# A change to a kernel

A Trainium2 kernel in raw Bass. Each change is traced through the code before it is run; then its result is given, and at the end why.

## The inputs

From the reference program:

~~~python
D_MODEL = 2048
BATCH = 1
SEQ = 256
DEPTH = 1
HEAD_DIM = 128
MIX_WIDTH = D_MODEL
A_WIDTH = MIX_WIDTH // 2
B_WIDTH = MIX_WIDTH - A_WIDTH
A_HEADS = A_WIDTH // HEAD_DIM
B_SUB_DIM = HEAD_DIM // 2
B_HEADS = B_WIDTH // (2 * B_SUB_DIM)
B_VDIM = 2 * B_SUB_DIM
IN_WIDTH = 3 * A_WIDTH + 3 * B_WIDTH
D_FF = 5632
ROPE_THETA = 500000.0
ROPE_FRACTION = 4
DILATED_PATTERNS = ((128, 1), (512, 4), (2048, 16))
Q_BLOCK = 128
EPS = 1e-6
kernel_name = "hybrid_dilated_diff_macaron_block"
_drawn_inputs = setup_inputs
def setup_inputs(seed: int = 0) -> dict:
    key = jax.random.key(seed)
    ks = jax.random.split(key, 20)
    f32 = jnp.float32
    def nrm(k, shape, scale):
        return jax.random.normal(k, shape, f32) * scale
    def gain(k, shape):
        return 1.0 + 0.02 * jax.random.normal(k, shape, f32)
    return {
        "x": jax.random.normal(ks[0], (BATCH, SEQ, D_MODEL), f32),
        "ffn1_norm": gain(ks[1], (DEPTH, D_MODEL)),
        "ffn1_w_in": nrm(ks[2], (DEPTH, D_MODEL, 2 * D_FF), D_MODEL ** -0.5),
        "ffn1_w_out": nrm(ks[3], (DEPTH, D_FF, D_MODEL), D_FF ** -0.5),
        "mix_norm": gain(ks[4], (DEPTH, D_MODEL)),
        "w_in": nrm(ks[5], (DEPTH, D_MODEL, IN_WIDTH), D_MODEL ** -0.5),
        "a_q_norm": gain(ks[6], (DEPTH, HEAD_DIM)),
        "a_k_norm": gain(ks[7], (DEPTH, HEAD_DIM)),
        "b_q_norm": gain(ks[8], (DEPTH, B_SUB_DIM)),
        "b_k_norm": gain(ks[9], (DEPTH, B_SUB_DIM)),
        "lambda_q1": nrm(ks[10], (DEPTH, B_SUB_DIM), 0.1),
        "lambda_k1": nrm(ks[11], (DEPTH, B_SUB_DIM), 0.1),
        "lambda_q2": nrm(ks[12], (DEPTH, B_SUB_DIM), 0.1),
        "lambda_k2": nrm(ks[13], (DEPTH, B_SUB_DIM), 0.1),
        "a_out_norm": gain(ks[14], (DEPTH, HEAD_DIM)),
        "b_out_norm": gain(ks[15], (DEPTH, B_VDIM)),
        "w_out": nrm(ks[16], (DEPTH, MIX_WIDTH, D_MODEL), MIX_WIDTH ** -0.5),
        "ffn2_norm": gain(ks[17], (DEPTH, D_MODEL)),
        "ffn2_w_in": nrm(ks[18], (DEPTH, D_MODEL, 2 * D_FF), D_MODEL ** -0.5),
        "ffn2_w_out": nrm(ks[19], (DEPTH, D_FF, D_MODEL), D_FF ** -0.5),
    }
def setup_inputs(seed=0):
    import zlib
    import numpy as np
    out = dict(_drawn_inputs(seed))
    spreads = {}
    factors = {'ffn1_norm': 4.724,
     'a_q_norm': 5.378,
     'a_k_norm': 5.477,
     'b_q_norm': 6.316,
     'b_k_norm': 5.483,
     'lambda_q1': 200.0,
     'a_out_norm': 99.676,
     'b_out_norm': 123.568,
     'ffn2_norm': 26.12,
     'lambda_q2': 59.568,
     'lambda_k2': 26.12}
    for name, (base, spread) in spreads.items():
        noise = np.random.default_rng([zlib.crc32(name.encode()), seed]).standard_normal(out[name].shape)
        drawn = base * np.exp(spread * noise) if base else spread * noise
        out[name] = __import__('jax').numpy.asarray(drawn.astype(out[name].dtype))
    for name, factor in factors.items():
        out[name] = (out[name] * factor).astype(out[name].dtype)
    return out
~~~

## The kernel

This version passes the check below. Parts that the changes do not touch are left out, as marked.

~~~python
from contextlib import ExitStack
import numpy as np
import concourse.bass as bass
from concourse import mybir
ALU = mybir.AluOpType
ACT = mybir.ActivationFunctionType
F32 = mybir.dt.float32
F32R = mybir.dt.float32r
I32 = mybir.dt.int32
AX_X = mybir.AxisListType.X
P = 128
SEQ = 256
TT = SEQ // P
D = 2048
FF = 5632
HD = 128
SUB = 64
NC = 512
KT = 4
KD = D // P
KF = FF // P
EPS = 1e-6
ROPE_THETA = 500000.0
PATTERNS = ((128, 1), (512, 4), (2048, 16))
SCALE_A = HD ** -0.5
SCALE_B = SUB ** -0.5
LAMBDA_INIT = 0.8 - 0.6 * float(np.exp(-0.3 * 0))
MASKED = -1e30
ROOT_MAGIC = 0x5F3759DF
RAW = 4
RING = 4
UK = 2
PARTS_D = [KT] * (KD // KT)
PARTS_F = [KT] * 8 + [3] * 4
assert sum(PARTS_F) == KF and len(PARTS_F) % RAW == 0
UNITS_D, UNITS_F = 2 * len(PARTS_D), 2 * len(PARTS_F)
FFN_ITERS = FF // NC
HEADS_C = NC // HD
GROUP_AT = (2, 3, 0, 1)
GROUPS = len(GROUP_AT)
IN_UNITS = 20
IN_PIECES = ((0, 0), (0, 1), (0, 2), (0, 3), (1, 3), (1, 0), (1, 1), (1, 2))
IN_FREED = (2, 4, 6, 11, 13, 15, 17, 20)
IN_RAW = ((0, 0, 2), (0, 2, 2), (1, 0, 2), (1, 2, 2), (2, 0, 2), (2, 2, 2),
          (3, 0, 2), (3, 0, 2), (3, 2, 2), (3, 0, 2), (3, 2, 2), (4, 2, 2), (4, 0, 2),
          (5, 0, 2), (5, 2, 2), (6, 0, 2), (6, 2, 2), (7, 0, 2), (7, 2, 1), (7, 3, 1))
P1, P5, P2, P6, P4, P3, P7 = range(6, 13)
SUM_OF = {P5: 1, P7: 2, P6: 3, P4: 4}
assert len(IN_RAW) == IN_UNITS and IN_UNITS % RING == 0
B_GROUPS = 2
HEADS = GROUPS * HEADS_C
B_HEADS = B_GROUPS * HEADS_C
SEG = 3 * len(PARTS_D)
N_IN, N_OUT, N_QKV, N_PROJ = FFN_ITERS * 8, 4 * len(PARTS_F), GROUPS * SEG, 4 * len(PARTS_D)
PROJ_ORDER = [(c, j) for j in range(3) for c in (0, 1)] + [(2, 0), (2, 1), (2, 2), (0, 3), (1, 3), (2, 3)] + [(3, j) for j in range(4)]
PROJ_BANK = (0, 1, 2, 1)
PIECE = np.cumsum([0, N_IN, N_OUT, N_QKV, N_PROJ, N_IN, N_OUT]).tolist()
UNIT = np.cumsum([0, FFN_ITERS * IN_UNITS, 2 * N_OUT, 2 * N_QKV, 2 * N_PROJ, FFN_ITERS * IN_UNITS, 2 * N_OUT]).tolist()
READS = np.cumsum([[0, 0, 0], [FFN_ITERS, 0, 0], [2, 2, 0], [6, 6, 0], [1, 2, 1], [FFN_ITERS, 0, 0], [2, 2, 0]], axis=0).tolist()
IN1, OUT1, QKV, PROJ, IN2, OUT2 = range(6)
ROWS = np.cumsum([0, 4, FFN_ITERS, 4, 4, 4, FFN_ITERS]).tolist()
R_NORM1, R_FFN1, R_NORMX, R_MIX, R_NORM2, R_FFN2 = range(6)
TAIL = (0, 1, 1, 1, 1, 1, 2, 1, 1, 1, 1, 1, 1, 1, 2)
assert len(TAIL) == SEG + 3 and sum(TAIL) <= 2 * PROJ_ORDER.index((0, 3))
assert sum(TAIL[:SEG - 1]) <= 2 * PROJ_ORDER.index((2, 0))
XG_TURN = {21: 0, 24: 1, 27: 2}
XG_UPDATE = {23: 0, 25: 1, 27: 2, 35: 3}
XG_SQUARE = {24: 0, 26: 1, 29: 2}
# ... lines 69 to 79 left out
    return np.ascontiguousarray(np.concatenate(parts, axis=1))
N_CONST = P + TT * SEQ + 2 * TT * 16 + 2 * TT * 8
def hybrid_layer_kernel(nc, x, ffn1_norm, ffn1_w_in, ffn1_w_out, mix_norm, w_in, a_q_norm, a_k_norm, b_q_norm,
# ... lines 83 to 86 left out
    def tiled(w):
        return w[0].rearrange("(c p) n -> p c n", p=P)
    with ExitStack() as ctx:
        def sb(name, shape, dt=F32, stack=ctx):
            return stack.enter_context(nc.sbuf_tensor(name, shape, dt))
        def sem(name):
            return ctx.enter_context(nc.semaphore(name))
        x_sb = sb("x_sb", [P, TT, D])
        rows = sb("rows", [P, 2, TT, NC])
# ... lines 96 to 99 left out
        h_hi = sb("h_hi", [P, KD, SEQ], F32R)
        h_lo = sb("h_lo", [P, KD, SEQ], F32R)
# ... lines 102 to 107 left out
        sumsq = sb("sumsq", [P, TT, 4])
        rstd = sb("rstd", [P, TT])
        lam = sb("lam", [P, 4])
        root = sb("root", [P, 48])
        with ExitStack() as hidden:
            act_hi = sb("act_hi", [P, KF, SEQ], F32R, hidden)
            act_lo = sb("act_lo", [P, KF, SEQ], F32R, hidden)
# ... lines 115 to 137 left out
        acc = [ctx.enter_context(nc.psum_tensor(f"acc{i}", [P, TT, NC], F32)) for i in range(2)]
        turn = [ctx.enter_context(nc.psum_tensor(f"turn{i}", [P, TT * NC], F32)) for i in range(2)]
# ... lines 140 to 151 left out
        for half in (16, 8):
# ... lines 153 to 161 left out
        raw_landed = [sem(f"raw_landed{i}") for i in range(RAW)]
        hi_ready = sem("hi_ready")
        lo_ready = sem("lo_ready")
        units_used = sem("units_used")
        bank_free = [sem(f"bank_free{i}") for i in range(3)]
        rows_ready = sem("rows_ready")
        rows_turned = sem("rows_turned")
        turn_hi = sem("turn_hi")
        turn_split = sem("turn_split")
# ... lines 171 to 177 left out
        s_ready = sem("s_ready")
        sum_ready = sem("sum_ready")
        partial_copied = sem("partial_copied")
        partial_added = sem("partial_added")
        up_ready = sem("up_ready")
        gated = sem("gated")
# ... lines 184 to 205 left out
        def wait_read(eng, stage, q):
            b, before = place(stage, q)
            eng.wait_ge(bank_free[b], READS[stage][b] + before + 1)
# ... lines 209 to 214 left out
        def tail():
            return [(SEG * (GROUPS - 1) + i, sum(TAIL[:i]), count) for i, count in enumerate(TAIL)]
        xg_at = [1, 0, 1, 0]
        block = ctx.enter_context(nc.Block())
        @block.sync
        def _(sp):
            def load(src, col, k0, count, slot, freed=None):
                if freed is not None:
                    sp.wait_ge(lo_ready, freed)
                sp.dma_start(w_raw[:, slot % RAW, 0:count, :],
                             src[:, k0:k0 + count, bass.ds(col, NC)]).then_inc(raw_landed[slot % RAW], 16)
            def load_chunk(src, col, parts, stage, p0, first=0):
                for j in range(first, len(parts)):
                    load(src, col, sum(parts[:j]), parts[j], j, 2 * (p0 + j - RAW + 1) + UNIT[stage])
            def load_in(src, s_in, i, first=0):
                for n in range(first, len(IN_PIECES)):
                    half, piece = IN_PIECES[n]
                    if n >= RAW:
                        freed = i * IN_UNITS + (UNIT[s_in] + IN_FREED[n - RAW])
                    elif isinstance(i, int) and i == 0:
                        freed = UNIT[s_in] + 2 * (n - RAW + 1)
                    else:
                        freed = i * IN_UNITS + (UNIT[s_in] - IN_UNITS + IN_FREED[n + RAW])
                    load(src, i * NC + half * FF, piece * KT, KT, n, freed)
            def ffn(w1, w2, s_in, s_out, gain):
                gate_up = tiled(w1)
                if s_in == IN2:
                    load_in(gate_up, s_in, 0)
                with sp.Fori(1, FFN_ITERS) as i:
                    load_in(gate_up, s_in, i)
                down = tiled(w2)
                for j in range(RAW):
                    load(down, 0, sum(PARTS_F[:j]), PARTS_F[j], j, UNIT[s_out] - IN_UNITS + IN_FREED[j + RAW])
                if gain is not None:
                    sp.wait_ge(units_used, UNIT[s_out] - IN_UNITS + P7 + 1)
                    sp.dma_start(gain_row[:, :], gain.to_broadcast([P, D])).then_inc(gain_landed, 16)
                load_chunk(down, 0, PARTS_F, s_out, 0, RAW)
                with sp.Fori(1, 4) as n:
                    load_chunk(down, n * NC, PARTS_F, s_out, n * len(PARTS_F))
# ... lines 254 to 264 left out
                sp.dma_start(dst, gain.to_broadcast([P, gain.shape[1]])).then_inc(const_landed, 16)
            for n, vec in enumerate((lambda_q1, lambda_k1, lambda_q2, lambda_k2)):
                sp.dma_start(lam_in[:, n, :], vec.to_broadcast([P, SUB])).then_inc(const_landed, 16)
            load_in(gate_up1, IN1, 0, RAW)
            ffn(ffn1_w_in, ffn1_w_out, IN1, OUT1, mix_norm)
            qkv_w = tiled(w_in)
            for g in range(GROUPS):
# ... lines 272 to 286 left out
        def _(pe):
# ... lines 288 to 298 left out
            def chunk(parts, u0, vs, lhs, bank, split=None):
                for v in vs:
                    if split is not None and v % 2 == 0:
                        pe.wait_ge(turn_split, split + v // 2 + 1)
                    k0, count = unit_k(parts, v)
                    unit(u0 + v, v % RING, k0, count, lhs, bank, v == 0, v == 2 * len(parts) - 1)
            def bank_wait(stage, b, uses):
                if not isinstance(uses, int) or READS[stage][b] + uses:
                    pe.wait_ge(bank_free[b], uses + READS[stage][b])
            def turn_rows(r, buf, split, pair=None):
                pair = buf if pair is None else pair
                pe.wait_ge(rows_ready, r + 1)
                if split is not None:
                    pe.wait_ge(turn_split, split)
                for k in range(4):
                    for t in range(TT):
                        mm = nc.tensor.transpose(turn4[pair][:, k, t * P:(t + 1) * P],
                                                 rows[:, buf, t, k * P:(k + 1) * P], ident)
                mm.then_inc(rows_turned, 1)
            h, act = (h_hi, h_lo), (act_hi, act_lo)
            def in_unit(u0, v, k0, count, bank, start, stop):
                unit(u0 + v, v % RING, k0, count, h, bank, start, stop)
            def form(u0, v, lhs, o, start, stop):
                pe.wait_ge(lo_ready, u0 + v + 1)
                hi, lo = lhs
                for kk in range(UK):
                    nc.tensor.matmul(o, hi[:, kk, :], w_hi[:, v % RING, kk, :], start=start and kk == 0, stop=False)
                    nc.tensor.matmul(o, hi[:, kk, :], w_lo[:, v % RING, kk, :], start=False, stop=False)
                    mm = nc.tensor.matmul(o, lo[:, kk, :], w_hi[:, v % RING, kk, :], start=False,
                                          stop=stop and kk == UK - 1)
                mm.then_inc(units_used, 1)
            def block_of(k0, t):
                return tuple(a[:, k0:k0 + UK, t * P:(t + 1) * P] for a in h)
            def sum_of(n):
                return s_hi[:, n - 1], s_lo[:, n - 1]
            def hidden(s_in, i, r0, n, first):
                u0 = i * IN_UNITS + UNIT[s_in]
                bank_wait(s_in, 0, i)
                for v in range(4):
                    if first and v % 2 == 0:
                        pe.wait_ge(turn_split, r0 - 4 + v // 2 + 1)
                    in_unit(u0, v, 2 * v, UK, 0, v == 0, False)
                    if first and s_in == IN1 and v == 0:
                        turn_rows(r0 - 2, xg_at[2], r0 - 3)
                turn_rows(i + (r0 - 1), 0, i + (r0 - 1))
                if first:
                    pe.wait_ge(turn_split, r0 - 1)
                for v in range(4, 6):
                    in_unit(u0, v, 2 * v, UK, 0, False, False)
                if first:
                    pe.wait_ge(turn_split, r0)
                    if s_in == IN2:
                        pe.wait_ge(bank_free[2], READS[s_in][2])
                if n or not first:
                    pe.wait_ge(partial_copied, i * 3 + 3 * FFN_ITERS * n)
                form(u0, P1, block_of(KD - 4, 0), partial[0], True, True)
                if first:
                    pe.wait_ge(s_ready, n + 1)
                if n or not first:
                    pe.wait_ge(partial_added, i + FFN_ITERS * n)
                form(u0, P5, sum_of(1), partial[1], True, True)
                form(u0, P2, block_of(KD - 2, 0), banks[0][:, 0, :], False, True)
                pe.wait_ge(partial_copied, i * 3 + (3 * FFN_ITERS * n + 1))
                form(u0, P6, sum_of(2), partial[0], True, True)
                form(u0, P4, block_of(KD - 2, 1), banks[0][:, 1, :], False, True)
                if first:
                    bank_wait(s_in, 1, 0)
                else:
                    pe.wait_ge(rows_ready, i + r0)
                form(u0, P3, sum_of(4), banks[1][:, 0, :], True, False)
                pe.wait_ge(partial_copied, i * 3 + (3 * FFN_ITERS * n + 2))
                form(u0, P7, sum_of(3), partial[0], True, True)
                for v in range(P7 + 1, IN_UNITS):
                    k0 = 2 * (v - P7 - 1) if v < IN_UNITS - 1 else KD - 5
                    count = IN_RAW[v][2]
                    pe.wait_ge(lo_ready, u0 + v + 1)
                    for kk in range(count):
                        for t in range(TT):
                            hi, lo = (a[:, k0 + kk, t * P:(t + 1) * P] for a in h)
                            o = banks[1][:, t, :]
                            begun = t == 0 or v > P7 + 1 or kk > 0
                            nc.tensor.matmul(o, hi, w_hi[:, v % RING, kk, :], start=not begun, stop=False)
                            nc.tensor.matmul(o, hi, w_lo[:, v % RING, kk, :], start=False, stop=False)
                            mm = nc.tensor.matmul(o, lo, w_hi[:, v % RING, kk, :], start=False,
                                                  stop=v == IN_UNITS - 1 and kk == count - 1)
                    mm.then_inc(units_used, 1)
            def down(s_out, i, r0, turns):
                for b in range(2):
                    u0 = i * (2 * UNITS_F) + UNIT[s_out] + b * UNITS_F
                    bank_wait(s_out, b, i)
                    chunk(PARTS_F, u0, range(4), act, b)
                    if b < turns:
                        r = i * 2 + (r0 + FFN_ITERS - 1 + b)
                        turn_rows(r, b, r - b)
                    chunk(PARTS_F, u0, range(4, 20), act, b)
                    pe.wait_ge(turn_split, r0 + FFN_ITERS)
                    chunk(PARTS_F, u0, range(20, UNITS_F), act, b)
            def ffn(s_in, s_out, r0, n, final):
                hidden(s_in, 0, r0, n, True)
                with pe.Fori(1, FFN_ITERS) as i:
                    hidden(s_in, i, r0, n, False)
                if final:
                    down(s_out, 0, r0, 1)
                    down(s_out, 1, r0, 0)
                else:
                    with pe.Fori(0, 2) as i:
                        down(s_out, i, r0, 2)
# ... lines 406 to 508 left out
        def _(act):
            def split_hi(stage, first, last, parts):
                for v in range(first, last):
                    u = UNIT[stage] + v
                    count = unit_k(parts, v % (2 * len(parts)))[1]
                    act.wait_ge(raw_landed[v // 2 % RAW], (PIECE[stage] // RAW + v // 2 // RAW + 1) * 16)
                    if u >= RING:
                        act.wait_ge(units_used, u - RING + 1)
                    k0 = v % 2 * UK
                    nc.scalar.activation(w_hi[:, v % RING, 0:count, :], w_raw[:, v // 2 % RAW, k0:k0 + count, :],
                                         ACT.Copy).then_inc(hi_ready, 1)
            def split_in_hi(s_in, i, n, first, last):
                for v in range(first, last):
                    later, w = divmod(v, IN_UNITS)
                    piece, k0, count = IN_RAW[w]
                    if w in SUM_OF:
                        act.wait_ge(sum_ready, i * 4 + (4 * FFN_ITERS * n + SUM_OF[w]))
                    else:
                        act.wait_ge(raw_landed[piece % RAW],
                                    i * 32 + (PIECE[s_in] // RAW + 2 * later + piece // RAW + 1) * 16)
                    if not isinstance(i, int) or UNIT[s_in] + v >= RING:
                        act.wait_ge(units_used, i * IN_UNITS + (UNIT[s_in] + v - RING + 1))
                    nc.scalar.activation(w_hi[:, v % RING, 0:count, :], w_raw[:, piece % RAW, k0:k0 + count, :],
                                         ACT.Copy).then_inc(hi_ready, 1)
            def turn_split_hi(r, dst, k, pair):
                act.wait_ge(rows_turned, r + 1)
                nc.scalar.activation(dst[:, bass.ds(k, 4), :], turn4[pair], ACT.Copy).then_inc(turn_hi, 1)
            def square_x(n, c):
                for t in range(TT):
                    before = 2 * (4 * n + c) + t
                    if before:
                        act.wait_ge(x_squared, before)
                    nc.scalar.activation(dump[:, :], x_sb[:, t, c * NC:(c + 1) * NC],
                                         ACT.Square, accum_out=sumsq[:, t, c:c + 1]).then_inc(x_squared, 1)
            def copy_partial(s_in, i):
                act.wait_ge(units_used, i * IN_UNITS + (UNIT[s_in] + P1 + 1))
                nc.scalar.activation(rows[:, 0, 0, :], partial[0], ACT.Copy).then_inc(partial_copied, 1)
            def silu(s_in, i):
                act.wait_ge(bank_free[0], i + (READS[s_in][0] + 1))
                for t in range(TT):
                    s = nc.scalar.activation(rows[:, 0, t, :], rows[:, 0, t, :], ACT.Silu, scale=rstd[:, t:t + 1])
                s.then_inc(gated, 1)
            def hidden(s_in, i, n):
                split_in_hi(s_in, i, n, 8, 10)
                copy_partial(s_in, i)
                split_in_hi(s_in, i, n, 10, 18)
                silu(s_in, i)
                split_in_hi(s_in, i, n, 18, 24)
            def ffn(s_in, s_out, r0, n, updated, final):
                split_in_hi(s_in, 0, n, 4, 6)
                updated()
                square_x(2 * n, 3)
                split_in_hi(s_in, 0, n, 6, 7)
                act.wait_ge(rows_turned, r0)
                nc.scalar.activation(rows[:, 1, 0, :].rearrange("p (k s) -> p k s", s=SEQ), turn4[0][:, 0:UK, :],
                                     ACT.Copy).then_inc(half_copied, 1)
                turn_split_hi(r0 - 1, h_hi, 12, 0)
                act.wait_ge(s_raw_ready, n + 1)
                nc.scalar.activation(s_hi[:, :, :, :].rearrange("p f k s -> p (f k s)"),
                                     rows[:, 0, :, :].rearrange("p t n -> p (t n)"), ACT.Copy).then_inc(s_hi_ready, 1)
                split_in_hi(s_in, 0, n, 7, 8)
                act.wait_ge(s_ready, n + 1)
                act.wait_ge(rstd_ready, 2 * n + 1)
                hidden(s_in, 0, n)
                with act.Fori(1, FFN_ITERS) as i:
                    split_in_hi(s_in, i, n, 4, 8)
                    turn_split_hi(i + (r0 - 1), act_hi, i * 4 - 4, 0)
                    hidden(s_in, i, n)
                for c in range(4):
                    first = c * UNITS_F
                    split_hi(s_out, first + 4, first + 6, PARTS_F)
                    if c and not final:
                        wait_read(act, s_out, c - 1)
                        square_x(2 * n + 1, c - 1)
                    split_hi(s_out, first + 6, first + 8, PARTS_F)
                    r = r0 + FFN_ITERS - 1 + c
                    if c == 0:
                        turn_split_hi(r, act_hi, KF - 4, 0)
                    elif not final:
                        turn_split_hi(r, h_hi, 4 * (c - 1), xg_at[c - 1])
                    last = first + UNITS_F if final and c == 3 else first + UNITS_F + 4
                    split_hi(s_out, first + 8, last, PARTS_F)
# ... lines 591 to 666 left out
            act.dma_start(cst[:, 0:P], consts[:, 0:P]).then_inc(ident_landed, 16)
            for c in range(2):
                turn_split_hi(ROWS[R_NORM1] + c, h_hi, 4 * c, xg_at[c])
                split_in_hi(IN1, 0, 0, c, c + 1)
            for c in range(2):
                act.wait_ge(x_landed[c], 32)
                square_x(0, c)
            split_in_hi(IN1, 0, 0, 2, 3)
            turn_split_hi(ROWS[R_NORM1] + 2, h_hi, 8, xg_at[2])
            split_in_hi(IN1, 0, 0, 3, 4)
            act.wait_ge(x_landed[2], 32)
            square_x(0, 2)
            ffn(IN1, OUT1, ROWS[R_FFN1], 0, lambda: act.wait_ge(x_landed[3], 32), False)
# ... lines 680 to 712 left out
        def _(dve):
            chain = [0]
            def link(ins):
                chain[0] += 1
                ins.then_inc(dve_chain, 1)
                dve.wait_ge(dve_chain, chain[0])
            def split_lo(stage, first, last, parts):
                for v in range(first, last):
                    count = unit_k(parts, v % (2 * len(parts)))[1]
                    dve.wait_ge(hi_ready, UNIT[stage] + v + 1)
                    k0 = v % 2 * UK
                    nc.vector.tensor_tensor(w_lo[:, v % RING, 0:count, :], w_raw[:, v // 2 % RAW, k0:k0 + count, :],
                                            w_hi[:, v % RING, 0:count, :].bitcast(F32),
                                            ALU.subtract).then_inc(lo_ready, 1)
            def split_in_lo(s_in, i, first, last):
                for v in range(first, last):
                    piece, k0, count = IN_RAW[v % IN_UNITS]
                    dve.wait_ge(hi_ready, i * IN_UNITS + (UNIT[s_in] + v + 1))
                    nc.vector.tensor_tensor(w_lo[:, v % RING, 0:count, :], w_raw[:, piece % RAW, k0:k0 + count, :],
                                            w_hi[:, v % RING, 0:count, :].bitcast(F32),
                                            ALU.subtract).then_inc(lo_ready, 1)
            def weight_sum(o, a, b, op):
                nc.vector.tensor_tensor(o, a, b, op).then_inc(sum_ready, 1)
            def turn_split_lo(r, dst_hi, dst_lo, k, pair):
                dve.wait_ge(turn_hi, r + 1)
                nc.vector.tensor_tensor(dst_lo[:, bass.ds(k, 4), :], turn4[pair],
                                        dst_hi[:, bass.ds(k, 4), :].bitcast(F32),
                                        ALU.subtract).then_inc(turn_split, 1)
# ... lines 741 to 755 left out
            def norm_factor(n):
                dve.wait_ge(x_squared, 8 * (n + 1))
                link(nc.vector.tensor_reduce(rstd[:, :], sumsq[:, :, :], AX_X, ALU.add))
                inverse_root(rstd[:, :], rstd[:, :], D, rstd_ready, n + 1)
# ... lines 760 to 765 left out
                                        ALU.mult).then_inc(rows_ready, 1)
            def add(o, psum, other):
                return nc.vector.tensor_tensor(o, psum, other, ALU.add)
            def hidden(s_in, i, n, turned):
                g_0, g_1 = (w_raw[:, 3, k:k + UK, :] for k in (0, UK))
                u_0, u_1 = (w_raw[:, 0, k:k + UK, :] for k in (0, UK))
                sums = i * 4 + 4 * FFN_ITERS * n
                copies = i * 3 + 3 * FFN_ITERS * n
                split_in_lo(s_in, i, 4, 7)
                dve.wait_ge(raw_landed[0], i * 32 + (PIECE[s_in] // RAW + 2) * 16)
                weight_sum(g_0, u_0, g_0, ALU.subtract)
                weight_sum(u_0, u_1, u_0, ALU.subtract)
                turned()
                split_in_lo(s_in, i, 7, 8)
                weight_sum(g_0, u_1, g_0, ALU.subtract)
                split_in_lo(s_in, i, 8, 9)
                dve.wait_ge(sum_ready, sums + 3)
                weight_sum(g_1, g_1, g_0, ALU.subtract)
                split_in_lo(s_in, i, 9, 13)
                dve.wait_ge(units_used, i * IN_UNITS + (UNIT[s_in] + P6 + 1))
                dve.wait_ge(partial_copied, copies + 1)
                add(rows[:, 1, 0, :], partial[0], rows[:, 0, 0, :]).then_inc(partial_copied, 1)
                split_in_lo(s_in, i, 13, 16)
                dve.wait_ge(units_used, i * IN_UNITS + (UNIT[s_in] + P7 + 1))
                dve.wait_ge(partial_copied, copies + 2)
                add(rows[:, 0, 1, :], partial[0], rows[:, 1, 0, :]).then_inc(partial_copied, 1)
                add(rows[:, 1, 0, :], partial[1], rows[:, 1, 0, :])
                split_in_lo(s_in, i, 16, 17)
                dve.wait_ge(partial_copied, copies + 3)
                add(rows[:, 1, 1, :], partial[1], rows[:, 0, 1, :]).then_inc(partial_added, 1)
                dve.wait_ge(partial_added, i + (FFN_ITERS * n + 1))
                add(rows[:, 0, :, :], acc[0][:, :, :], rows[:, 0, :, :]).then_inc(bank_free[0], 1)
                split_in_lo(s_in, i, 17, 24)
                dve.wait_ge(units_used, i * IN_UNITS + (UNIT[s_in] + IN_UNITS))
                add(rows[:, 1, :, :], acc[1][:, :, :], rows[:, 1, :, :]).then_inc(up_ready, 1)
                dve.wait_ge(up_ready, i + (FFN_ITERS * n + 1))
                dve.wait_ge(gated, i + (FFN_ITERS * n + 1))
                for t in range(TT):
                    s = nc.vector.scalar_tensor_tensor(rows[:, 0, t, :], rows[:, 1, t, :], rstd[:, t:t + 1],
                                                       rows[:, 0, t, :], ALU.mult, ALU.mult)
                s.then_inc(rows_ready, 1)
            def activation_sums(n, r):
                x_1 = rows[:, 1, 0, :].rearrange("p (k s) -> p k s", s=SEQ)
                a_11, a_21 = x_1[:, :, 0:P], x_1[:, :, P:2 * P]
                a_12, a_22 = turn4[0][:, UK:2 * UK, 0:P], turn4[0][:, UK:2 * UK, P:2 * P]
                sums = rows[:, 0, :, :].rearrange("p t (g k s) -> p (t g) k s", g=2, k=UK)
                dve.wait_ge(half_copied, n + 1)
                dve.wait_ge(turn_hi, r)
                link(nc.vector.tensor_tensor(sums[:, 0], a_22, a_21, ALU.add))
                nc.vector.tensor_tensor(sums[:, 2], a_11, a_21, ALU.subtract)
                link(nc.vector.tensor_tensor(sums[:, 1], sums[:, 0], a_11, ALU.subtract))
                nc.vector.tensor_tensor(sums[:, 3], a_12, sums[:, 1], ALU.subtract).then_inc(s_raw_ready, 1)
            def split_sums(n):
                dve.wait_ge(s_hi_ready, n + 1)
                nc.vector.tensor_tensor(s_lo[:, :, :, :].rearrange("p f k s -> p (f k s)"),
                                        rows[:, 0, :, :].rearrange("p t n -> p (t n)"),
                                        s_hi[:, :, :, :].rearrange("p f k s -> p (f k s)").bitcast(F32),
                                        ALU.subtract).then_inc(s_ready, 1)
# ... lines 824 to 829 left out
                s.then_inc(bank_free[bank], 1)
                wait_read(dve, stage, c)
            def ffn(s_in, s_out, r0, n, final):
                def first_turned():
                    activation_sums(n, r0)
                    turn_split_lo(r0 - 1, h_hi, h_lo, 12, 0)
                    split_sums(n)
                    norm_factor(2 * n)
                    if n == 0:
                        lambda_sums()
                hidden(s_in, 0, n, first_turned)
                with dve.Fori(1, FFN_ITERS) as i:
                    hidden(s_in, i, n, lambda: turn_split_lo(i + (r0 - 1), act_hi, act_lo, i * 4 - 4, 0))
                for c in range(4):
                    first = c * UNITS_F
                    split_lo(s_out, first + 4, first + 8, PARTS_F)
                    r = r0 + FFN_ITERS - 1 + c
                    if c == 0:
                        turn_split_lo(r, act_hi, act_lo, KF - 4, 0)
                    elif not final:
                        turn_split_lo(r, h_hi, h_lo, 4 * (c - 1), xg_at[c - 1])
                    last = first + UNITS_F if final and c == 3 else first + UNITS_F + 4
                    split_lo(s_out, first + 8, last, PARTS_F)
                    update_x(s_out, c, UNITS_F * (c + 1), 0.5)
                    if not final:
                        if c == 0:
                            dve.wait_ge(gain_landed, 16)
                        gain_x(r + 1, c, r)
            def lambda_sums():
                dve.wait_ge(const_landed, 16 * 11)
                pairs = lam_in[:, :, :].rearrange("p (n two) d -> p n two d", two=2)
                link(nc.vector.tensor_tensor(lam_prod[:, :, :], pairs[:, :, 0, :], pairs[:, :, 1, :], ALU.mult))
                nc.vector.tensor_reduce(lam[:, 0:2], lam_prod[:, :, :], AX_X, ALU.add).then_inc(lam_sums, 1)
                link(nc.vector.tensor_scalar(g_bo, g_bo, 1.0 - LAMBDA_INIT, None, ALU.mult))
# ... lines 864 to 946 left out
                gain_x(ROWS[R_NORM1] + c, c, 0)
            for c in range(3):
                if c == 2:
                    split_in_lo(IN1, 0, 2, 3)
                turn_split_lo(ROWS[R_NORM1] + c, h_hi, h_lo, 4 * c, xg_at[c])
                if c:
                    dve.wait_ge(x_landed[c + 1], 32)
                    gain_x(ROWS[R_NORM1] + c + 1, c + 1, c)
                if c < 2:
                    split_in_lo(IN1, 0, c, c + 1)
            split_in_lo(IN1, 0, 3, 4)
            ffn(IN1, OUT1, ROWS[R_FFN1], 0, False)
            for g in range(GROUPS):
                for j in range(SEG):
# ... lines 961 to 1000 left out
            def link(ins):
                chain[0] += 1
                ins.then_inc(pool_chain, 1)
                pool.wait_ge(pool_chain, chain[0])
# ... lines 1005 to 1023 left out
_INS = ["x", "ffn1_norm", "ffn1_w_in", "ffn1_w_out", "mix_norm", "w_in", "a_q_norm", "a_k_norm", "b_q_norm",
        "b_k_norm", "lambda_q1", "lambda_k1", "lambda_q2", "lambda_k2", "a_out_norm", "b_out_norm", "w_out",
        "ffn2_norm", "ffn2_w_in", "ffn2_w_out"]
def kernel(**inputs):
# ... lines 1028 to 1032 left out
    args = [nc.dram_tensor(n, a.shape, mybir.dt.from_np(a.dtype), kind="ExternalInput").ap()
            for n, a in arrays.items()]
    out = nc.dram_tensor("out_y", (1, SEQ, D), F32, kind="ExternalOutput").ap()
# ... lines 1036 to 1039 left out
~~~

## The check

Each version is built for the chip and then run in the instruction-level simulator with its race detector on. The run must end, and the outputs must be finite and agree with the reference within bounds. A version can fail by a data race, a semaphore race, a deadlock, NaN or inf, wrong values, a read of memory that it has not written, or a refusal by the build. The simulator fills memory that was never written with NaN and refuses most reads of bytes that still belong to an earlier tile.

## Change 1, to the kernel above

~~~diff
--- before.py
+++ after.py
@@ -39,8 +39,10 @@
 GROUP_AT = (2, 3, 0, 1)
 GROUPS = len(GROUP_AT)
 IN_UNITS = 20
+IN_LOOPS = FFN_ITERS - 1
+IN_FIRST = 16
 IN_PIECES = ((0, 0), (0, 1), (0, 2), (0, 3), (1, 3), (1, 0), (1, 1), (1, 2))
-IN_FREED = (2, 4, 6, 11, 13, 15, 17, 20)
+IN_FREED = (2, 4, 6, 11, 14, 16, 18, 20)
 IN_RAW = ((0, 0, 2), (0, 2, 2), (1, 0, 2), (1, 2, 2), (2, 0, 2), (2, 2, 2),
           (3, 0, 2), (3, 0, 2), (3, 2, 2), (3, 0, 2), (3, 2, 2), (4, 2, 2), (4, 0, 2),
           (5, 0, 2), (5, 2, 2), (6, 0, 2), (6, 2, 2), (7, 0, 2), (7, 2, 1), (7, 3, 1))
@@ -55,7 +57,8 @@
 PROJ_ORDER = [(c, j) for j in range(3) for c in (0, 1)] + [(2, 0), (2, 1), (2, 2), (0, 3), (1, 3), (2, 3)] + [(3, j) for j in range(4)]
 PROJ_BANK = (0, 1, 2, 1)
 PIECE = np.cumsum([0, N_IN, N_OUT, N_QKV, N_PROJ, N_IN, N_OUT]).tolist()
-UNIT = np.cumsum([0, FFN_ITERS * IN_UNITS, 2 * N_OUT, 2 * N_QKV, 2 * N_PROJ, FFN_ITERS * IN_UNITS, 2 * N_OUT]).tolist()
+UNITS_IN = IN_FIRST + IN_LOOPS * IN_UNITS
+UNIT = np.cumsum([0, UNITS_IN, 2 * N_OUT, 2 * N_QKV, 2 * N_PROJ, UNITS_IN, 2 * N_OUT]).tolist()
 READS = np.cumsum([[0, 0, 0], [FFN_ITERS, 0, 0], [2, 2, 0], [6, 6, 0], [1, 2, 1], [FFN_ITERS, 0, 0], [2, 2, 0]], axis=0).tolist()
 IN1, OUT1, QKV, PROJ, IN2, OUT2 = range(6)
 ROWS = np.cumsum([0, 4, FFN_ITERS, 4, 4, 4, FFN_ITERS]).tolist()
@@ -108,7 +111,7 @@
         sumsq = sb("sumsq", [P, TT, 4])
         rstd = sb("rstd", [P, TT])
         lam = sb("lam", [P, 4])
-        root = sb("root", [P, 48])
+        root = sb("root", [P, 56])
         with ExitStack() as hidden:
             act_hi = sb("act_hi", [P, KF, SEQ], F32R, hidden)
             act_lo = sb("act_lo", [P, KF, SEQ], F32R, hidden)
@@ -226,21 +229,22 @@
             def load_chunk(src, col, parts, stage, p0, first=0):
                 for j in range(first, len(parts)):
                     load(src, col, sum(parts[:j]), parts[j], j, 2 * (p0 + j - RAW + 1) + UNIT[stage])
-            def load_in(src, s_in, i, first=0):
-                for n in range(first, len(IN_PIECES)):
-                    half, piece = IN_PIECES[n]
+            def load_first(src, s_in, first=0):
+                for n in range(first, 2 * len(PARTS_D)):
+                    load(src, n // len(PARTS_D) * FF, n % len(PARTS_D) * KT, KT, n, UNIT[s_in] + 2 * (n - RAW + 1))
+            def load_in(src, s_in, i):
+                base = UNIT[s_in] + IN_FIRST
+                for n, (half, piece) in enumerate(IN_PIECES):
                     if n >= RAW:
-                        freed = i * IN_UNITS + (UNIT[s_in] + IN_FREED[n - RAW])
-                    elif isinstance(i, int) and i == 0:
-                        freed = UNIT[s_in] + 2 * (n - RAW + 1)
+                        freed = i * IN_UNITS + (base + IN_FREED[n - RAW])
                     else:
-                        freed = i * IN_UNITS + (UNIT[s_in] - IN_UNITS + IN_FREED[n + RAW])
-                    load(src, i * NC + half * FF, piece * KT, KT, n, freed)
+                        freed = i * IN_UNITS + (base - IN_UNITS + IN_FREED[n + RAW])
+                    load(src, i * NC + (NC + half * FF), piece * KT, KT, n, freed)
             def ffn(w1, w2, s_in, s_out, gain):
                 gate_up = tiled(w1)
                 if s_in == IN2:
-                    load_in(gate_up, s_in, 0)
-                with sp.Fori(1, FFN_ITERS) as i:
+                    load_first(gate_up, s_in)
+                with sp.Fori(0, IN_LOOPS) as i:
                     load_in(gate_up, s_in, i)
                 down = tiled(w2)
                 for j in range(RAW):
@@ -265,7 +269,7 @@
                 sp.dma_start(dst, gain.to_broadcast([P, gain.shape[1]])).then_inc(const_landed, 16)
             for n, vec in enumerate((lambda_q1, lambda_k1, lambda_q2, lambda_k2)):
                 sp.dma_start(lam_in[:, n, :], vec.to_broadcast([P, SUB])).then_inc(const_landed, 16)
-            load_in(gate_up1, IN1, 0, RAW)
+            load_first(gate_up1, IN1, RAW)
             ffn(ffn1_w_in, ffn1_w_out, IN1, OUT1, mix_norm)
             qkv_w = tiled(w_in)
             for g in range(GROUPS):
@@ -331,42 +335,39 @@
                 return tuple(a[:, k0:k0 + UK, t * P:(t + 1) * P] for a in h)
             def sum_of(n):
                 return s_hi[:, n - 1], s_lo[:, n - 1]
-            def hidden(s_in, i, r0, n, first):
-                u0 = i * IN_UNITS + UNIT[s_in]
-                bank_wait(s_in, 0, i)
+            def hidden_first(s_in, r0):
+                u0 = UNIT[s_in]
+                bank_wait(s_in, 0, 0)
+                if s_in == IN1:
+                    chunk(PARTS_D, u0, range(1), h, 0, r0 - 4)
+                    turn_rows(r0 - 2, xg_at[2], r0 - 3)
+                    chunk(PARTS_D, u0, range(1, 4), h, 0, r0 - 4)
+                else:
+                    chunk(PARTS_D, u0, range(4), h, 0, r0 - 4)
+                turn_rows(r0 - 1, 0, r0 - 1)
+                chunk(PARTS_D, u0, range(4, 8), h, 0, r0 - 4)
+                bank_wait(s_in, 1, 0)
+                chunk(PARTS_D, u0 + 8, range(8), h, 1)
+            def hidden(s_in, i, r0, n):
+                u0 = i * IN_UNITS + (UNIT[s_in] + IN_FIRST)
+                copies = i * 3 + 3 * IN_LOOPS * n
+                bank_wait(s_in, 0, i + 1)
                 for v in range(4):
-                    if first and v % 2 == 0:
-                        pe.wait_ge(turn_split, r0 - 4 + v // 2 + 1)
                     in_unit(u0, v, 2 * v, UK, 0, v == 0, False)
-                    if first and s_in == IN1 and v == 0:
-                        turn_rows(r0 - 2, xg_at[2], r0 - 3)
-                turn_rows(i + (r0 - 1), 0, i + (r0 - 1))
-                if first:
-                    pe.wait_ge(turn_split, r0 - 1)
+                pe.wait_ge(s_ready, n + 1)
+                turn_rows(i + r0, 0, i + r0)
                 for v in range(4, 6):
                     in_unit(u0, v, 2 * v, UK, 0, False, False)
-                if first:
-                    pe.wait_ge(turn_split, r0)
-                    if s_in == IN2:
-                        pe.wait_ge(bank_free[2], READS[s_in][2])
-                if n or not first:
-                    pe.wait_ge(partial_copied, i * 3 + 3 * FFN_ITERS * n)
+                if s_in == IN2:
+                    pe.wait_ge(bank_free[2], READS[s_in][2])
                 form(u0, P1, block_of(KD - 4, 0), partial[0], True, True)
-                if first:
-                    pe.wait_ge(s_ready, n + 1)
-                if n or not first:
-                    pe.wait_ge(partial_added, i + FFN_ITERS * n)
                 form(u0, P5, sum_of(1), partial[1], True, True)
                 form(u0, P2, block_of(KD - 2, 0), banks[0][:, 0, :], False, True)
-                pe.wait_ge(partial_copied, i * 3 + (3 * FFN_ITERS * n + 1))
+                pe.wait_ge(partial_copied, copies + 1)
                 form(u0, P6, sum_of(2), partial[0], True, True)
                 form(u0, P4, block_of(KD - 2, 1), banks[0][:, 1, :], False, True)
-                if first:
-                    bank_wait(s_in, 1, 0)
-                else:
-                    pe.wait_ge(rows_ready, i + r0)
                 form(u0, P3, sum_of(4), banks[1][:, 0, :], True, False)
-                pe.wait_ge(partial_copied, i * 3 + (3 * FFN_ITERS * n + 2))
+                pe.wait_ge(partial_copied, copies + 2)
                 form(u0, P7, sum_of(3), partial[0], True, True)
                 for v in range(P7 + 1, IN_UNITS):
                     k0 = 2 * (v - P7 - 1) if v < IN_UNITS - 1 else KD - 5
@@ -394,9 +395,9 @@
                     pe.wait_ge(turn_split, r0 + FFN_ITERS)
                     chunk(PARTS_F, u0, range(20, UNITS_F), act, b)
             def ffn(s_in, s_out, r0, n, final):
-                hidden(s_in, 0, r0, n, True)
-                with pe.Fori(1, FFN_ITERS) as i:
-                    hidden(s_in, i, r0, n, False)
+                hidden_first(s_in, r0)
+                with pe.Fori(0, IN_LOOPS) as i:
+                    hidden(s_in, i, r0, n)
                 if final:
                     down(s_out, 0, r0, 1)
                     down(s_out, 1, r0, 0)
@@ -522,12 +523,11 @@
                     later, w = divmod(v, IN_UNITS)
                     piece, k0, count = IN_RAW[w]
                     if w in SUM_OF:
-                        act.wait_ge(sum_ready, i * 4 + (4 * FFN_ITERS * n + SUM_OF[w]))
+                        act.wait_ge(sum_ready, i * 4 + (4 * IN_LOOPS * n + SUM_OF[w]))
                     else:
                         act.wait_ge(raw_landed[piece % RAW],
-                                    i * 32 + (PIECE[s_in] // RAW + 2 * later + piece // RAW + 1) * 16)
-                    if not isinstance(i, int) or UNIT[s_in] + v >= RING:
-                        act.wait_ge(units_used, i * IN_UNITS + (UNIT[s_in] + v - RING + 1))
+                                    i * 32 + (PIECE[s_in] // RAW + 2 * later + piece // RAW + 3) * 16)
+                    act.wait_ge(units_used, i * IN_UNITS + (UNIT[s_in] + IN_FIRST + v - RING + 1))
                     nc.scalar.activation(w_hi[:, v % RING, 0:count, :], w_raw[:, piece % RAW, k0:k0 + count, :],
                                          ACT.Copy).then_inc(hi_ready, 1)
             def turn_split_hi(r, dst, k, pair):
@@ -541,10 +541,10 @@
                     nc.scalar.activation(dump[:, :], x_sb[:, t, c * NC:(c + 1) * NC],
                                          ACT.Square, accum_out=sumsq[:, t, c:c + 1]).then_inc(x_squared, 1)
             def copy_partial(s_in, i):
-                act.wait_ge(units_used, i * IN_UNITS + (UNIT[s_in] + P1 + 1))
+                act.wait_ge(units_used, i * IN_UNITS + (UNIT[s_in] + IN_FIRST + P1 + 1))
                 nc.scalar.activation(rows[:, 0, 0, :], partial[0], ACT.Copy).then_inc(partial_copied, 1)
             def silu(s_in, i):
-                act.wait_ge(bank_free[0], i + (READS[s_in][0] + 1))
+                act.wait_ge(bank_free[0], i + (READS[s_in][0] + 2))
                 for t in range(TT):
                     s = nc.scalar.activation(rows[:, 0, t, :], rows[:, 0, t, :], ACT.Silu, scale=rstd[:, t:t + 1])
                 s.then_inc(gated, 1)
@@ -555,24 +555,30 @@
                 silu(s_in, i)
                 split_in_hi(s_in, i, n, 18, 24)
             def ffn(s_in, s_out, r0, n, updated, final):
-                split_in_hi(s_in, 0, n, 4, 6)
+                split_hi(s_in, 4, 6, PARTS_D)
                 updated()
                 square_x(2 * n, 3)
-                split_in_hi(s_in, 0, n, 6, 7)
-                act.wait_ge(rows_turned, r0)
+                split_hi(s_in, 6, 8, PARTS_D)
+                turn_split_hi(r0 - 1, h_hi, 12, 0)
+                split_hi(s_in, 8, 9, PARTS_D)
+                act.wait_ge(turn_split, r0)
                 nc.scalar.activation(rows[:, 1, 0, :].rearrange("p (k s) -> p k s", s=SEQ), turn4[0][:, 0:UK, :],
                                      ACT.Copy).then_inc(half_copied, 1)
-                turn_split_hi(r0 - 1, h_hi, 12, 0)
+                split_hi(s_in, 9, 10, PARTS_D)
                 act.wait_ge(s_raw_ready, n + 1)
                 nc.scalar.activation(s_hi[:, :, :, :].rearrange("p f k s -> p (f k s)"),
                                      rows[:, 0, :, :].rearrange("p t n -> p (t n)"), ACT.Copy).then_inc(s_hi_ready, 1)
-                split_in_hi(s_in, 0, n, 7, 8)
+                split_hi(s_in, 10, 12, PARTS_D)
                 act.wait_ge(s_ready, n + 1)
                 act.wait_ge(rstd_ready, 2 * n + 1)
-                hidden(s_in, 0, n)
-                with act.Fori(1, FFN_ITERS) as i:
+                act.wait_ge(units_used, UNIT[s_in] + UNITS_D)
+                for t in range(TT):
+                    s = nc.scalar.activation(rows[:, 0, t, :], acc[0][:, t, :], ACT.Silu, scale=rstd[:, t:t + 1])
+                s.then_inc(bank_free[0], 1)
+                split_hi(s_in, 12, 20, PARTS_D)
+                with act.Fori(0, IN_LOOPS) as i:
                     split_in_hi(s_in, i, n, 4, 8)
-                    turn_split_hi(i + (r0 - 1), act_hi, i * 4 - 4, 0)
+                    turn_split_hi(i + r0, act_hi, i * 4, 0)
                     hidden(s_in, i, n)
                 for c in range(4):
                     first = c * UNITS_F
@@ -727,7 +733,7 @@
             def split_in_lo(s_in, i, first, last):
                 for v in range(first, last):
                     piece, k0, count = IN_RAW[v % IN_UNITS]
-                    dve.wait_ge(hi_ready, i * IN_UNITS + (UNIT[s_in] + v + 1))
+                    dve.wait_ge(hi_ready, i * IN_UNITS + (UNIT[s_in] + IN_FIRST + v + 1))
                     nc.vector.tensor_tensor(w_lo[:, v % RING, 0:count, :], w_raw[:, piece % RAW, k0:k0 + count, :],
                                             w_hi[:, v % RING, 0:count, :].bitcast(F32),
                                             ALU.subtract).then_inc(lo_ready, 1)
@@ -766,51 +772,52 @@
                                         ALU.mult).then_inc(rows_ready, 1)
             def add(o, psum, other):
                 return nc.vector.tensor_tensor(o, psum, other, ALU.add)
-            def hidden(s_in, i, n, turned):
+            def hidden(s_in, i, n, r):
+                u0 = UNIT[s_in] + IN_FIRST
                 g_0, g_1 = (w_raw[:, 3, k:k + UK, :] for k in (0, UK))
                 u_0, u_1 = (w_raw[:, 0, k:k + UK, :] for k in (0, UK))
-                sums = i * 4 + 4 * FFN_ITERS * n
-                copies = i * 3 + 3 * FFN_ITERS * n
+                sums = i * 4 + 4 * IN_LOOPS * n
+                copies = i * 3 + 3 * IN_LOOPS * n
+                done = i + (IN_LOOPS * n + 1)
                 split_in_lo(s_in, i, 4, 7)
-                dve.wait_ge(raw_landed[0], i * 32 + (PIECE[s_in] // RAW + 2) * 16)
+                dve.wait_ge(raw_landed[0], i * 32 + (PIECE[s_in] // RAW + 4) * 16)
                 weight_sum(g_0, u_0, g_0, ALU.subtract)
                 weight_sum(u_0, u_1, u_0, ALU.subtract)
-                turned()
+                turn_split_lo(r, act_hi, act_lo, i * 4, 0)
                 split_in_lo(s_in, i, 7, 8)
                 weight_sum(g_0, u_1, g_0, ALU.subtract)
                 split_in_lo(s_in, i, 8, 9)
                 dve.wait_ge(sum_ready, sums + 3)
                 weight_sum(g_1, g_1, g_0, ALU.subtract)
                 split_in_lo(s_in, i, 9, 13)
-                dve.wait_ge(units_used, i * IN_UNITS + (UNIT[s_in] + P6 + 1))
+                dve.wait_ge(units_used, i * IN_UNITS + (u0 + P6 + 1))
                 dve.wait_ge(partial_copied, copies + 1)
                 add(rows[:, 1, 0, :], partial[0], rows[:, 0, 0, :]).then_inc(partial_copied, 1)
                 split_in_lo(s_in, i, 13, 16)
-                dve.wait_ge(units_used, i * IN_UNITS + (UNIT[s_in] + P7 + 1))
+                dve.wait_ge(units_used, i * IN_UNITS + (u0 + P7 + 1))
                 dve.wait_ge(partial_copied, copies + 2)
                 add(rows[:, 0, 1, :], partial[0], rows[:, 1, 0, :]).then_inc(partial_copied, 1)
                 add(rows[:, 1, 0, :], partial[1], rows[:, 1, 0, :])
                 split_in_lo(s_in, i, 16, 17)
                 dve.wait_ge(partial_copied, copies + 3)
                 add(rows[:, 1, 1, :], partial[1], rows[:, 0, 1, :]).then_inc(partial_added, 1)
-                dve.wait_ge(partial_added, i + (FFN_ITERS * n + 1))
+                dve.wait_ge(partial_added, done)
                 add(rows[:, 0, :, :], acc[0][:, :, :], rows[:, 0, :, :]).then_inc(bank_free[0], 1)
                 split_in_lo(s_in, i, 17, 24)
-                dve.wait_ge(units_used, i * IN_UNITS + (UNIT[s_in] + IN_UNITS))
+                dve.wait_ge(units_used, i * IN_UNITS + (u0 + IN_UNITS))
                 add(rows[:, 1, :, :], acc[1][:, :, :], rows[:, 1, :, :]).then_inc(up_ready, 1)
-                dve.wait_ge(up_ready, i + (FFN_ITERS * n + 1))
-                dve.wait_ge(gated, i + (FFN_ITERS * n + 1))
+                dve.wait_ge(up_ready, done)
+                dve.wait_ge(gated, done)
                 for t in range(TT):
                     s = nc.vector.scalar_tensor_tensor(rows[:, 0, t, :], rows[:, 1, t, :], rstd[:, t:t + 1],
                                                        rows[:, 0, t, :], ALU.mult, ALU.mult)
                 s.then_inc(rows_ready, 1)
-            def activation_sums(n, r):
+            def activation_sums(n):
                 x_1 = rows[:, 1, 0, :].rearrange("p (k s) -> p k s", s=SEQ)
                 a_11, a_21 = x_1[:, :, 0:P], x_1[:, :, P:2 * P]
                 a_12, a_22 = turn4[0][:, UK:2 * UK, 0:P], turn4[0][:, UK:2 * UK, P:2 * P]
                 sums = rows[:, 0, :, :].rearrange("p t (g k s) -> p (t g) k s", g=2, k=UK)
                 dve.wait_ge(half_copied, n + 1)
-                dve.wait_ge(turn_hi, r)
                 link(nc.vector.tensor_tensor(sums[:, 0], a_22, a_21, ALU.add))
                 nc.vector.tensor_tensor(sums[:, 2], a_11, a_21, ALU.subtract)
                 link(nc.vector.tensor_tensor(sums[:, 1], sums[:, 0], a_11, ALU.subtract))
@@ -830,16 +837,24 @@
                 s.then_inc(bank_free[bank], 1)
                 wait_read(dve, stage, c)
             def ffn(s_in, s_out, r0, n, final):
-                def first_turned():
-                    activation_sums(n, r0)
-                    turn_split_lo(r0 - 1, h_hi, h_lo, 12, 0)
-                    split_sums(n)
-                    norm_factor(2 * n)
-                    if n == 0:
-                        lambda_sums()
-                hidden(s_in, 0, n, first_turned)
-                with dve.Fori(1, FFN_ITERS) as i:
-                    hidden(s_in, i, n, lambda: turn_split_lo(i + (r0 - 1), act_hi, act_lo, i * 4 - 4, 0))
+                split_lo(s_in, 4, 8, PARTS_D)
+                turn_split_lo(r0 - 1, h_hi, h_lo, 12, 0)
+                norm_factor(2 * n)
+                split_lo(s_in, 8, 9, PARTS_D)
+                activation_sums(n)
+                split_lo(s_in, 9, 10, PARTS_D)
+                split_sums(n)
+                split_lo(s_in, 10, 20, PARTS_D)
+                if n == 0:
+                    lambda_sums()
+                dve.wait_ge(bank_free[0], READS[s_in][0] + 1)
+                dve.wait_ge(units_used, UNIT[s_in] + 2 * UNITS_D)
+                for t in range(TT):
+                    s = nc.vector.scalar_tensor_tensor(rows[:, 0, t, :], acc[1][:, t, :], rstd[:, t:t + 1],
+                                                       rows[:, 0, t, :], ALU.mult, ALU.mult)
+                s.then_inc(rows_ready, 1)
+                with dve.Fori(0, IN_LOOPS) as i:
+                    hidden(s_in, i, n, i + r0)
                 for c in range(4):
                     first = c * UNITS_F
                     split_lo(s_out, first + 4, first + 8, PARTS_F)
~~~

### Trace

1. The hunks in order.
- Constants: `IN_LOOPS` = 10 and `IN_FIRST` = 16 are new; `IN_FREED` entries 13, 15, 17 become 14, 16, 18.
- `UNIT`: an input stage has 16 + 10*20 = 216 units instead of 220.
- `root` grows from 48 to 56 columns, 32 bytes a partition.
- SP: `load_first` carries the first eight pieces; `load_in` covers ten trips from column NC; this touches `w_raw`, `raw_landed`, `lo_ready`.
- PE: `hidden_first` uses plain chunks on banks 0 and 1; `hidden` loses its `first` cases and the waits before P1, P5 and P3.
- ACT: `split_in_hi` gets other bases for `sum_ready`, `raw_landed` and `units_used`, and the `units_used` wait becomes unconditional; `copy_partial` and `silu` are rebased; `ffn` is reworked.
- DVE: `split_in_lo` is rebased by `IN_FIRST`; `hidden`, `activation_sums` and `ffn` are reworked.

2. Unit and piece counts. `PIECE` still uses `N_IN` = 88 = 8 + 10*8, so SP sends 88 pieces. Units: 16 in the first column block (eight a half, four pieces of two units each) and 20 a trip. 216 is a multiple of `RING` = 4, so `v % RING` agrees across stages. This closes on those sums.

3. `IN_FREED`. From `IN_RAW`, piece 4 is read by units 11 and 12, piece 5 by 13 and 14, piece 6 by 15 and 16, piece 7 by 17 to 19. The old values 13, 15, 17, 20 are the tight ones. The new 14, 16, 18 wait for one more `lo_ready`, which only delays a load. The units meant by those values (13, 15, 17) come from other pieces that are already loaded, so no cycle arises here.

4. Loop bases on ACT. For trip i = 0, v = 4 reads piece 2: the wait is (0 + 0 + 0 + 3)*16 = 48 on `raw_landed[2]`. Slot 2 gets piece 2 and piece 6 of the first block, then piece 2 of the loop: third landing, 48. For v = 20, `later` = 1: (0 + 2 + 0 + 3)*16 = 80 on slot 0, the fifth landing, right. In the last trip, i = 9: 288 + 80 = 368 = 23*16; the down projection's first piece is landing 22 + 1 = 23. The loop form is consistent.
`units_used` for v = 4: 16 + 4 - 4 + 1 = 17, the unit that last held ring slot 0 in this numbering. Right for the loop.

5. The PE waits that were removed. Is `partial[0]` rewritten by P1 before DVE has read it? `turn_rows(i + r0, 0, i + r0)` now precedes P1 and waits `rows_ready` >= i + r0 + 1. In trip i >= 1 that increment comes from the last instruction of DVE's `hidden` for trip i - 1. It stands behind `dve.wait_ge(partial_added, done)` and the wait on `up_ready`. `partial_added` comes from the add that reads `partial[1]` after `partial_copied` reached `copies + 3`, so the partial reads are behind that wait. P3 on bank 1 is covered by the same row: `up_ready` comes from the read of `acc[1]`. In trip 0 the row comes after the DVE read of `acc[1]` in `ffn`; the first loop of that read uses t = 0 and its increment is on t = 1, on one in-order engine. No fault is seen here.

6. First block on PE. `chunk(PARTS_D, u0, range(4, 8), h, 0, r0 - 4)` waits `turn_split` r0 - 1 at v = 4 and r0 at v = 6. These match the k range 8 to 11 and 12 to 15. `unit` is left out, but it was already used in this way by other stages.

7. Who splits units 0 to 3 of the first block? `ffn` on ACT begins at `split_hi(s_in, 4, 6, PARTS_D)`, so units 0 to 3 come from the prologue. The prologue as printed is:
`split_in_hi(IN1, 0, 0, c, c + 1)` for c = 0, 1, then `split_in_hi(IN1, 0, 0, 2, 3)` and `(…, 3, 4)`.
No hunk touches it. The hunk offsets confirm this: `-555,24 +555,30` adds six lines, and the next hunk is `-727,7 +733,7`, an offset of exactly six. So the prologue calls the rebased function.

8. The values for the first call, v = 0, i = 0, n = 0:
- `later, w` = 0, 0; piece 0; w is not in `SUM_OF`.
- `act.wait_ge(raw_landed[0], 0*32 + (0 + 0 + 0 + 3) * 16)` = 48.
- `act.wait_ge(units_used, 0 + (0 + 16 + 0 - 4 + 1))` = 13.
Before, the first was 16, and the second was skipped because `UNIT[s_in] + v >= RING` was false.

9. Can `raw_landed[0]` reach 48? The initial loads of pieces 0 to 3 lie in left-out lines; in the passing numbering slot 0 has one landing, 16, before `load_first(gate_up1, IN1, RAW)`. That call starts with n = 4 on slot 0, `freed` = 0 + 2*(4 - 4 + 1) = 2, so SP stops on `lo_ready` >= 2.

10. Can `lo_ready` reach 2? DVE's prologue calls `split_in_lo(IN1, 0, c, c + 1)` with c = 0, also untouched; the last hunk is at line 830, and these calls come after it. Its wait is `hi_ready` >= 0 + (0 + 16 + 0 + 1) = 17. `hi_ready` is raised by ACT's splits, and ACT is held in its first split with `hi_ready` = 0. So `lo_ready` stays 0.

11. Can `units_used` reach 13? PE's units wait on `lo_ready` for their own weights: `form` shows `pe.wait_ge(lo_ready, u0 + v + 1)`, and `unit` is left out. Even if PE ran without that wait, the landing count in step 9 stays at 16 and ACT stays blocked. The cycle is ACT -> `raw_landed[0]` (SP) -> `lo_ready` (DVE) -> `hi_ready` (ACT). It holds on every schedule.

12. Remaining places, briefly. `square_x(0, c)` and the first `ffn` come after the blocked instruction on ACT, so nothing of the new activation sums or the SiLU read of `acc[0]` is reached. Those accesses look ordered: `act.wait_ge(turn_split, r0)` stands before the copy of `turn4[0]`, and `act.wait_ge(units_used, UNIT[s_in] + UNITS_D)` before the read of `acc[0]`. Whether the prologue for IN2 has the same fault depends on left-out lines. The growth of `root` is 32 bytes; the total cannot be formed. All new operands are fp32 in PSUM or SBUF on VectorE or ScalarE; the DVE product takes one tensor input from PSUM, `acc[1]`, which the Trainium skill's PSUM page allows.

13. Weighing. The only certain fault is the prologue's use of the rebased split functions, met at the very first weight split, before any new memory access. No race or refused operand precedes it in the printed lines. The forecast is a deadlock: ACT waits for 48 on `raw_landed[0]`, SP for 2 on `lo_ready`, DVE for 17 on `hi_ready`.

Verdict before the run: it deadlocks (chance of passing: 2 in 100).

### Result

The version deadlocked.

~~~text
DeadlockException: Deadlock detected!
simulate(): machine quiescent with 43 timeline(s) still parked — deadlock:
  core 0 I-5818: parked on SemWait { wait: SyncWait { sync_type: semaphore, id: 107, ant_name: Some("raw_landed0"), wait_mode: sem_ge_imm, wait_value: Some(48), wait_reg: None }, receive_overhead_ns: 4 }
  core 0 I-763: parked on SemWait { wait: SyncWait { sync_type: semaphore, id: 112, ant_name: Some("lo_ready"), wait_mode: sem_ge_imm, wait_value: Some(1), wait_reg: None }, receive_overhead_ns: 29 }
  core 0 I-7656: parked on SemWait { wait: SyncWait { sync_type: semaphore, id: 111, ant_name: Some("hi_ready"), wait_mode: sem_ge_imm, wait_value: Some(17), wait_reg: None }, receive_overhead_ns: 7 }
  core 0 I-76: parked on SemWait { wait: SyncWait { sync_type: semaphore, id: 112, ant_name: Some("lo_ready"), wait_mode: sem_ge_imm, wait_value: Some(2), wait_reg: None }, receive_overhead_ns: 0 }
[cut]
~~~

## Trying a fix

Steps 7 to 10 found this. The message shows ACT's 48 on `raw_landed0`, DVE's 17 on `hi_ready` and SP's 2 on `lo_ready`; the 1 on `lo_ready` is likely PE's first unit. The list is cut. Units 0 to 3 need the unshifted `split_hi` and `split_lo`.

~~~diff
--- before.py
+++ after.py
@@ -674,11 +674,11 @@
             for c in range(2):
                 turn_split_hi(ROWS[R_NORM1] + c, h_hi, 4 * c, xg_at[c])
-                split_in_hi(IN1, 0, 0, c, c + 1)
+                split_hi(IN1, c, c + 1, PARTS_D)
             for c in range(2):
                 act.wait_ge(x_landed[c], 32)
                 square_x(0, c)
-            split_in_hi(IN1, 0, 0, 2, 3)
+            split_hi(IN1, 2, 3, PARTS_D)
             turn_split_hi(ROWS[R_NORM1] + 2, h_hi, 8, xg_at[2])
-            split_in_hi(IN1, 0, 0, 3, 4)
+            split_hi(IN1, 3, 4, PARTS_D)
             act.wait_ge(x_landed[2], 32)
             square_x(0, 2)
@@ -963,5 +963,5 @@
             for c in range(3):
                 if c == 2:
-                    split_in_lo(IN1, 0, 2, 3)
+                    split_lo(IN1, 2, 3, PARTS_D)
                 turn_split_lo(ROWS[R_NORM1] + c, h_hi, h_lo, 4 * c, xg_at[c])
                 if c:
@@ -969,6 +969,6 @@
                     gain_x(ROWS[R_NORM1] + c + 1, c + 1, c)
                 if c < 2:
-                    split_in_lo(IN1, 0, c, c + 1)
-            split_in_lo(IN1, 0, 3, 4)
+                    split_lo(IN1, c, c + 1, PARTS_D)
+            split_lo(IN1, 3, 4, PARTS_D)
             ffn(IN1, OUT1, ROWS[R_FFN1], 0, False)
             for g in range(GROUPS):
~~~

Unit 0 now waits for 16 on `raw_landed[0]`, skips `units_used`, and raises `hi_ready` to the 1 that DVE awaits. Units 0 to 3 keep their slots, pieces and counts of two. The patch adds no space. The risk is a second fault hidden until now: the reordered first block, the left-out entry to IN2, or the larger `root`. The printed counts of both blocks and the loop close, so a pass is likely. Chance of passing: 86 in 100.

The patched version passed the check.

The pass confirms that the six prologue calls were the whole of what stopped the run, and that the reordered first block, the entry to IN2 and the larger `root` hide no second fault that the check finds; the patched version was not run on a chip. The patch cures the fault: it adds no order beyond what the data needs and gives up no part of the change. The ACT and DVE hunks were run only together.

## Why change 1 failed

A wait can be met only by increments that are not themselves ordered behind it. The rule comes from the code's waits and increments. Before the change `split_in_hi` and `split_in_lo` counted from the start of the stage, so the same prologue calls asked for the first landing in their slots and for the first four splits. Moving the bases past the first block made them ask for later ones. A chip would hang too: the Trainium skill, in "Debugging Trainium Hangs", names an unsatisfiable set of semaphore waits as a cause.

The trace in hindsight. The forecast before the run was right. Steps 7 to 10 decided it, and they hold.

Step 3 is false in "which only delays a load". That is so between loop trips, but at i = 0 the load of n = 0 waits for UNIT + 16 - 20 + 14 = UNIT + 10, exactly when units 8 and 9 of the first block have finished with piece 4. The old 13 would give UNIT + 9, one unit too early. Likewise 16 and 18 give 12 and 14, where 15 and 17 would give 11 and 13.

The initial landings in step 9 rested on left-out lines, and the deadlock bears them out. Step 12 left the IN2 prologue open; the patched version changes only IN1 calls and passes.

To carry over. When a shared helper's semaphore bases are moved to a later starting point, evaluate its waits at every remaining call site, the prologue's untouched calls included, and compare them with the increments that can have happened by then.
